# A change to a kernel

A Trainium2 kernel in Tile for eight cores. Each change is traced through the code before it is run; then its result is given, and at the end why.

## The reference

~~~python
import jax, jax.numpy as jnp
from jax import lax
import numpy as np
D_MODEL = 2048
BATCH = 1
SEQ = 512
DEPTH = 1
D_MIX = D_MODEL
WIDTH_A = D_MIX // 2
WIDTH_B = D_MIX - WIDTH_A
CHUNK = 128
HEADS_A = 8
DH_A = WIDTH_A // HEADS_A
HEADS_B = 16
DH_B = WIDTH_B // HEADS_B
Q_BLOCK = 128
EPS = 1e-6
SPLIT_SIZES = (WIDTH_A, WIDTH_A, WIDTH_A, WIDTH_B, WIDTH_B, WIDTH_B, WIDTH_B, HEADS_B)
D_IN = sum(SPLIT_SIZES)
kernel_name = "hybrid_gmlp_forgetting_attn_block"
def _split_points(sizes):
    pts, acc = [], 0
    for s in sizes[:-1]:
        acc += s
        pts.append(acc)
    return pts
def rms_norm(x, g):
    xf = x.astype(jnp.float32)
    y = xf * lax.rsqrt(jnp.mean(xf * xf, axis=-1, keepdims=True) + EPS)
    return (y * g.astype(jnp.float32)).astype(x.dtype)
def layer_norm(x, g, b):
    xf = x.astype(jnp.float32)
    mu = jnp.mean(xf, axis=-1, keepdims=True)
    xc = xf - mu
    var = jnp.mean(xc * xc, axis=-1, keepdims=True)
    y = xc * lax.rsqrt(var + EPS) * g.astype(jnp.float32) + b.astype(jnp.float32)
    return y.astype(x.dtype)
def chunked_spatial_gating(u, v, ln_g, ln_b, w_s, b_s):
    bsz, s, _ = v.shape
    n = s // CHUNK
    v = layer_norm(v, ln_g, ln_b)
    vc = v.reshape(bsz, n, CHUNK, HEADS_A, DH_A)
    causal = jnp.tril(jnp.ones((CHUNK, CHUNK), dtype=bool))
    w = jnp.where(causal[None], w_s, jnp.zeros_like(w_s))
    mixed = jnp.einsum('hts,bnshd->bnthd', w, vc) + b_s.T[None, None, :, :, None]
    return u * mixed.reshape(bsz, s, WIDTH_A)
def forgetting_attention(q, k, v, f_logit, b_f):
    bsz, s, _ = q.shape
    nb = s // Q_BLOCK
    to_heads = lambda t: t.reshape(bsz, s, HEADS_B, DH_B).transpose(0, 2, 1, 3)
    q, k, v = to_heads(q), to_heads(k), to_heads(v)
    log_f = jax.nn.log_sigmoid(f_logit.astype(jnp.float32) + b_f.astype(jnp.float32))
    F = jnp.cumsum(log_f, axis=1).transpose(0, 2, 1)
    qb = q.reshape(bsz, HEADS_B, nb, Q_BLOCK, DH_B).transpose(2, 0, 1, 3, 4)
    Fb = F.reshape(bsz, HEADS_B, nb, Q_BLOCK).transpose(2, 0, 1, 3)
    k_pos = jnp.arange(s)
    scale = DH_B ** -0.5
    def block(args):
        qi, Fi, i = args
        q_pos = i * Q_BLOCK + jnp.arange(Q_BLOCK)
        logits = jnp.einsum('bhqd,bhkd->bhqk', qi, k).astype(jnp.float32) * scale
        logits = logits + (Fi[..., :, None] - F[..., None, :])
        logits = jnp.where(q_pos[:, None] >= k_pos[None, :], logits, -jnp.inf)
        p = jax.nn.softmax(logits, axis=-1)
        return jnp.einsum('bhqk,bhkd->bhqd', p.astype(v.dtype), v)
    out = lax.map(block, (qb, Fb, jnp.arange(nb)))
    return out.transpose(1, 0, 3, 2, 4).reshape(bsz, s, WIDTH_B)
def setup_float32(seed: int = 0) -> dict:
    key = jax.random.key(0)
    ks = jax.random.split(key, 16)
    f32 = jnp.float32
    nrm = lambda k, shape: jax.random.normal(k, shape, dtype=f32)
    row_scale = (1.0 / jnp.sqrt(jnp.arange(1, CHUNK + 1, dtype=f32)))[None, None, :, None]
    b_f = jnp.linspace(1.0, 5.0, HEADS_B, dtype=f32)[None, :] + 0.1 * nrm(ks[11], (DEPTH, HEADS_B))
    return {
        "x": nrm(ks[0], (BATCH, SEQ, D_MODEL)),
        "c": nrm(ks[1], (BATCH, D_MODEL)),
        "norm_g": 1.0 + 0.1 * nrm(ks[2], (DEPTH, D_MODEL)),
        "w_ada": nrm(ks[3], (DEPTH, D_MODEL, 3 * D_MODEL)) * D_MODEL ** -0.5,
        "b_ada": 0.01 * nrm(ks[4], (DEPTH, 3 * D_MODEL)),
        "w_in": nrm(ks[5], (DEPTH, D_MODEL, D_IN)) * D_MODEL ** -0.5,
        "ln_v_g": 1.0 + 0.1 * nrm(ks[6], (DEPTH, WIDTH_A)),
        "ln_v_b": 0.01 * nrm(ks[7], (DEPTH, WIDTH_A)),
        "w_s": nrm(ks[8], (DEPTH, HEADS_A, CHUNK, CHUNK)) * row_scale,
        "b_s": 1.0 + 0.1 * nrm(ks[9], (DEPTH, HEADS_A, CHUNK)),
        "b_f": b_f,
        "w_out": nrm(ks[10], (DEPTH, D_MIX, D_MODEL)) * D_MIX ** -0.5,
        "final_g": 1.0 + 0.1 * nrm(ks[12], (D_MODEL,)),
    }
def reference_float32(x, c, norm_g, w_ada, b_ada, w_in, ln_v_g, ln_v_b, w_s, b_s, b_f, w_out, final_g):
    cond = jax.nn.silu(c)
    pts = _split_points(SPLIT_SIZES)
    for l in range(DEPTH):
        mod = cond @ w_ada[l] + b_ada[l]
        shift, scale, gate = jnp.split(mod, 3, axis=-1)
        h = rms_norm(x, norm_g[l]) * (1.0 + scale[:, None, :]) + shift[:, None, :]
        z = h @ w_in[l]
        u_a, v_a, g_a, q_b, k_b, v_b, g_b, f_b = jnp.split(z, pts, axis=-1)
        y_a = chunked_spatial_gating(jax.nn.gelu(u_a, approximate=False),
                                     jax.nn.gelu(v_a, approximate=False),
                                     ln_v_g[l], ln_v_b[l], w_s[l], b_s[l]) * jax.nn.silu(g_a)
        y_b = forgetting_attention(q_b, k_b, v_b, f_b, b_f[l]) * jax.nn.silu(g_b)
        y = jnp.concatenate([y_a, y_b], axis=-1) @ w_out[l]
        x = x + gate[:, None, :] * y
    return rms_norm(x, final_g)
_drawn_inputs = setup_float32
def setup_float32(seed=0):
    import zlib
    import numpy as np
    out = dict(_drawn_inputs(seed))
    spreads = {}
    factors = {'b_ada': 4.974, 'ln_v_b': 8.0}
    for name, (base, spread) in spreads.items():
        noise = np.random.default_rng([zlib.crc32(name.encode()), seed]).standard_normal(out[name].shape)
        drawn = base * np.exp(spread * noise) if base else spread * noise
        out[name] = __import__('jax').numpy.asarray(drawn.astype(out[name].dtype))
    for name, factor in factors.items():
        out[name] = (out[name] * factor).astype(out[name].dtype)
    return out
def setup_inputs():
    return {k: jnp.asarray(v).astype(jnp.bfloat16) for k, v in setup_float32(0).items()}
def reference(**inputs):
    out = reference_float32(**{k: v.astype(jnp.float32) for k, v in inputs.items()})
    return jax.tree.map(lambda v: v.astype(jnp.bfloat16), out)
~~~

## The kernel

This version passes the check below.

~~~python
from contextlib import ExitStack
from concourse import mybir
import concourse.bass as bass
from concourse.kernels.custom_comms.operand import DstId, remote_transfer
from concourse.kernels.custom_comms.subchip_allgather import plan
from concourse.libnrt import PhysicalAddress
bf = mybir.dt.bfloat16
f32 = mybir.dt.float32
i32 = mybir.dt.int32
ACT = mybir.ActivationFunctionType
ALU = mybir.AluOpType
AX = mybir.AxisListType
ET = mybir.EngineType
PS = bass.MemoryType.PSUM
EPS = 1e-6
NEG = -1.0e30
def input_shard_spec():
    r = ("core_a", "core_b", "hbm")
    return {
        "c": (None, r),
        "w_ada": (None, r, None),
        "ln_v_g": (None, r),
        "ln_v_b": (None, r),
        "w_s": (None, r, None, None),
        "b_s": (None, r, None),
        "b_f": (None, r),
        "w_out": (None, None, r),
        "final_g": (r,),
    }
def kernel(tc, ins, outs):
    nc = tc.nc
    x, c, w_ada, b_ada, w_in = ins["x"], ins["c"], ins["w_ada"], ins["b_ada"], ins["w_in"]
    out = outs[0]
    V, S, T, G, D = nc.vector, nc.scalar, nc.tensor, nc.gpsimd, nc.sync
    dep = lambda a, b: tc.add_manual_dep(
        a.ins, b.ins.name, mybir.DependencyInfo(mybir.DependencyClass.Sync, mybir.DependencyReason.DATA), reason="order")
    with ExitStack() as es:
        sb = es.enter_context(tc.tile_pool(name="sb", bufs=1))
        rot = es.enter_context(tc.tile_pool(name="rot", bufs=2))
        rot3 = es.enter_context(tc.tile_pool(name="rot3", bufs=4))
        pz = es.enter_context(tc.tile_pool(name="pz", bufs=4, space=PS))
        pq = es.enter_context(tc.tile_pool(name="pq", bufs=2, space=PS))
        pt = es.enter_context(tc.tile_pool(name="pt", bufs=1, space=PS))
        pm = es.enter_context(tc.tile_pool(name="pm", bufs=1, space=PS))
        def t(shape, dt, name):
            return sb.tile(shape, dt, name=name)
        modr = t([128, 9, 32], f32, "modr")
        xq = [t([128, 4, 8, 64], bf, f"xq{q}") for q in range(4)]
        x1r = t([128, 2, 4, 2, 68], bf, "x1r")
        R01 = t([128, 2, 2, 256], bf, "R01")
        R2 = t([128, 2, 256], bf, "R2")
        R3 = t([128, 2, 256], bf, "R3")
        str_ = t([128, 8, 8], f32, "statr")
        gr = t([128, 8, 2], f32, "gater")
        yr = [t([128, 8, 2, 128], bf, f"yr{i}") for i in range(4)]
        fr = [t([128, 8, 129], f32, f"fr{i}") for i in range(3)]
        fr3 = [t([128, 8, 65], f32, f"frh{i}") for i in range(2)]
        ident = t([128, 128], bf, "ident")
        G.memset(ident[:], 0.0)
        G.affine_select(out=ident[:], in_=ident[:], compare_op=ALU.not_equal, fill=1.0, base=0,
                        pattern=[[-1, 128]], channel_multiplier=1)
        eps = t([128, 1], f32, "eps")
        G.memset(eps[:], EPS)
        ones = t([128, 128], f32, "ones")
        G.memset(ones[:], 1.0)
        triu = t([128, 128], f32, "triu")
        G.affine_select(out=triu[:], in_=ones[:], compare_op=ALU.is_ge, fill=0.0, base=0,
                        pattern=[[1, 128]], channel_multiplier=-1)
        mneg = t([128, 128], bf, "mneg")
        G.memset(mneg[:], 0.0)
        G.affine_select(out=mneg[:], in_=mneg[:], compare_op=ALU.is_ge, fill=NEG, base=0,
                        pattern=[[-1, 128]], channel_multiplier=1)
        idf = t([128, 128], f32, "idf")
        G.tensor_copy(out=idf[:], in_=ident[:])
        qa, ka = x1r[:, 0], x1r[:, 1]
        zx1 = t([128, 2, 4, 2, 68], bf, "zx1")
        G.memset(zx1[:], 8.0)
        scr = t([128, 4], f32, "scr")
        dummy = t([128, 512], bf, "dummy")
        G.memset(dummy[:], 0.0)
        es.enter_context(nc.allow_low_precision(reason="bf16 data path"))
        cc = es.enter_context(tc.collective(
            replica_groups=[list(range(8))],
            shared_outs=[modr[:, 0:8]] + [b[:] for b in (*xq, x1r, R01, R2, R3, str_, gr, *yr, *fr, *fr3)],
            sems=20))
        sems = list(cc.sems)
        def bcast(o, i, **kw):
            s = sems.pop(0)
            n = cc.remote_dma_broadcast_einops(o, i, remote_sem=s, **kw)
            trig = cc.last_trigger
            cc.wait_inc(s, n, acquire=[o])
            return trig
        def pairx(o, i):
            s = sems.pop(0)
            for arm in tc.SwitchCoreId([ET.Pool], n=128):
                me = plan(2, arm.node_id_4 & 1)[arm.pa.phys]
                tr_ = []
                for d, w in enumerate(me.writes):
                    pa = PhysicalAddress.from_phys(w.dst)
                    tr_.append(remote_transfer(dst_ids=[DstId(rid=pa.rid, pnc=pa.pnc)], dma_engine_mask=w.engines,
                                               remote_sem=s.sem, src=i[:, d], dst=o[:, me.rank]))
                cc.remote_dma_fused(tr_)
            cc.wait_inc(s, 16, acquire=[o])
        es.enter_context(tc.manual_schedule(engines={ET.PE, ET.Activation, ET.DVE, ET.SP}))
        chain = []
        def load(o, i, gate=4):
            d = D.dma_start(out=o, in_=i)
            if len(chain) >= gate:
                dep(d, chain[-gate])
            chain.append(d)
            return d
        pid = D.partition_id()
        xown = t([64, 2048], bf, "xown")
        D.dma_start(out=xown[:], in_=x[0, bass.ds(pid * 64, 64), :])
        cc2 = t([128, 2], bf, "cc2")
        pack = t([64, 128], bf, "pack")
        wada = [t([128, 2, 2, 1024], bf, f"wada{s}") for s in range(2)]
        wadg = t([128, 2, 2048], bf, "wadg")
        ada_src = w_ada[0, :, 0:4096].rearrange("(k p) (g h c) -> p h k g c", p=128, g=2, h=2)
        S.dma_start(out=wada[0][:, 0, 0], in_=ada_src[:, 0, 0, 0])
        S.dma_start(out=cc2[:], in_=c[0, :].rearrange("(k p) -> p k", p=128))
        S.dma_start(out=wada[0][:, 0, 1], in_=ada_src[:, 0, 0, 1])
        S.activation(out=scr[:, 0:1], in_=eps[:], func=ACT.Gelu)
        load(wada[0][:, 1], ada_src[:, 0, 1])
        D.dma_start(out=pack[0:48, :], in_=b_ada[0, :].rearrange("(k p) -> k p", p=128))
        D.dma_start(out=pack[48:64, :], in_=ins["norm_g"][0, :].rearrange("(k p) -> k p", p=128))
        bsT = t([128, 1], bf, "bsT")
        lng = t([128, 128], bf, "lng")
        lnb = t([128, 128], bf, "lnb")
        bfb = t([128, 2], bf, "bfb")
        wsn = t([128, 128], bf, "wsn")
        fgb = t([128, 256], bf, "fgb")
        w1 = t([128, 16, 386], bf, "w1")
        w2 = t([128, 16, 512], bf, "w2")
        par = pid % 2
        wr = w_in[0].rearrange("(k p) c -> p k c", p=128)
        fsrc = w_in[0, :, bass.ds(pid * 2 + 7168, 2)].rearrange("(k p) c -> p k c", p=128)
        o1 = pid * 128 + par * 896 + 3072
        o2 = pid * 128 + par * 1920
        o3 = pid * 128 + par * 896 + 5120
        ova = pid * 128 + 1024
        def ld1(k, n, flip=False):
            ps_ = [(256, 128, ova), (0, 256, o1)]
            for d, w, o in (ps_[::-1] if flip else ps_):
                load(w1[:, k:k + n, d:d + w], wr[:, k:k + n, bass.ds(o, w)])
        def ld2(k, n):
            for d, o in ((0, o2), (256, o3)):
                load(w2[:, k:k + n, d:d + 256], wr[:, k:k + n, bass.ds(o, 256)])
        load(wada[1][:, 0], ada_src[:, 1, 0])
        load(wada[1][:, 1], ada_src[:, 1, 1])
        ld1(0, 4)
        load(w1[:, :, 384:386], fsrc)
        la = chain[-2]
        D.dma_start(out=bfb[:], in_=ins["b_f"][0, :].unsqueeze(0).to_broadcast([128, 2]))
        lb = []
        ld1(4, 4)
        lb.append(chain[-1])
        ld1(8, 4)
        lb.append(chain[-1])
        ld1(12, 4, True)
        lb.append(chain[-1])
        nw2 = len(chain)
        ld2(0, 4)
        D.dma_start(out=wsn[:], in_=ins["w_s"][0, 0])
        D.dma_start(out=bsT[:], in_=ins["b_s"][0, 0, :].unsqueeze(1))
        ld2(4, 4)
        lx = len(chain)
        ld2(8, 4)
        ld2(12, 4)
        lx = chain[lx:lx + 1]
        load(wadg[:], w_ada[0, :, 4096:6144].rearrange("(k p) c -> p k c", p=128))
        bgb = t([128, 256], bf, "bgb")
        wo = t([128, 16, 256], bf, "wo")
        xs = t([128, 4, 256], bf, "xs")
        D.dma_start(out=bgb[:], in_=b_ada[0, bass.ds(pid * 256 + 4096, 256)].unsqueeze(0).to_broadcast([128, 256]))
        D.dma_start(out=lng[:], in_=ins["ln_v_g"][0, :].unsqueeze(0).to_broadcast([128, 128]))
        D.dma_start(out=lnb[:], in_=ins["ln_v_b"][0, :].unsqueeze(0).to_broadcast([128, 128]))
        load(wo[:, 0:8], ins["w_out"][0, 0:1024].rearrange("(k p) c -> p k c", p=128))
        load(wo[:, 8:16], ins["w_out"][0, 1024:2048].rearrange("(k p) c -> p k c", p=128))
        load(xs[:], x[0, :, bass.ds(pid * 256, 256)].rearrange("(n p) c -> p n c", p=128))
        D.dma_start(out=fgb[:], in_=ins["final_g"][:].unsqueeze(0).to_broadcast([128, 256]))
        th = t([128, 2], f32, "th")
        ch = t([128, 2], f32, "ch")
        cO = t([128, 2], bf, "cO")
        S.activation(out=th[:], in_=cc2[:], func=ACT.Tanh, scale=0.5)
        V.tensor_scalar(out=ch[:], in0=cc2[:], scalar1=0.5, scalar2=None, op0=ALU.mult)
        V.scalar_tensor_tensor(out=cO[:], in0=th[:], scalar=1.0, in1=ch[:], op0=ALU.add, op1=ALU.mult)
        S.activation(out=scr[:, 1:2], in_=eps[:], func=ACT.Sqrt)
        xn = t([64, 2048], bf, "xn")
        sq = xn
        ssum = t([64, 2], f32, "ssum")
        rst = t([64, 1], f32, "rst")
        h0 = 1088
        S.activation(out=sq[:, 0:h0], in_=xown[:, 0:h0], func=ACT.Square, accum_out=ssum[:, 0:1])
        V.scalar_tensor_tensor(out=sq[:, h0:2048], in0=xown[:, h0:2048], scalar=1.0, in1=xown[:, h0:2048],
                               op0=ALU.mult, op1=ALU.mult, accum_out=ssum[:, 1:2])
        V.tensor_scalar(out=ssum[:, 1:2], in0=ssum[:, 1:2], scalar1=1.0 / 2048, scalar2=EPS, op0=ALU.mult, op1=ALU.add)
        S.activation(out=rst[:], in_=ssum[:, 0:1], func=ACT.Sqrt, scale=1.0 / 2048, bias=ssum[:, 1:2])
        V.reciprocal(out=rst[:], in_=rst[:])
        packT = t([128, 64], f32, "packT")
        ps = pt.tile([128, 64], bf, name="t")
        T.transpose(out=ps[:], in_=pack[:], identity=ident[0:64, 0:64])
        S.copy(out=packT[:], in_=ps[:])
        xnT = t([128, 16, 64], bf, "xnT")
        def own(q):
            V.tensor_scalar(out=xn[:, q * 512:(q + 1) * 512], in0=xown[:, q * 512:(q + 1) * 512],
                            scalar1=rst[:], scalar2=None, op0=ALU.mult)
            pp = pq.tile([128, 4, 64], bf, name="q")
            for k in range(4):
                T.transpose(out=pp[:, k, :], in_=xn[:, (q * 4 + k) * 128:(q * 4 + k + 1) * 128],
                            identity=ident[0:64, 0:64])
            return pp
        def own2(q, pp):
            tt = V.tensor_tensor(out=xnT[:, q * 4:(q + 1) * 4, :], in0=pp[:],
                            in1=packT[:, 48 + q * 4:52 + q * 4].unsqueeze(2).to_broadcast([128, 4, 64]), op=ALU.mult)
            return tt
        def xsend(q):
            return bcast(xq[q][:], xnT[:, q * 4:(q + 1) * 4, :], repeat="R p k t -> S p k R t")
        hT = t([128, 16, 512], bf, "hT")
        ms = t([128, 32], f32, "ms")
        def gemv(s):
            gp = pt.tile([128, 16], f32, name="t")
            for g in range(2):
                for j in range(8):
                    col = g * 8 + j
                    for kk in range(2):
                        T.matmul(out=gp[:, col:col + 1], lhsT=wada[s][:, kk, g, j * 128:(j + 1) * 128],
                                 rhs=cO[:, kk:kk + 1], start=(kk == 0), stop=(kk == 1))
            S.copy(out=ms[:, s * 16:(s + 1) * 16], in_=gp[:])
        def make_h(k):
            V.tensor_scalar(out=hT[:, k, :], in0=xq[k // 4][:, k % 4].rearrange("p r t -> p (r t)"),
                            scalar1=asc[:, k // 8, 8 + k % 8:9 + k % 8], scalar2=asc[:, k // 8, k % 8:k % 8 + 1], op0=ALU.mult, op1=ALU.add)
        def warm(n):
            wz = pt.tile([128, 512], f32, name="t")
            for _ in range(n):
                T.matmul(out=wz[:], lhsT=ident[:], rhs=dummy[:], start=True, stop=True)
        asc = t([128, 2, 16], f32, "asc")
        for s in range(2):
            G.tensor_copy(out=modr[:, 8, s * 16:s * 16 + 8], in_=packT[:, s * 8:8 + s * 8])
            G.tensor_scalar(out=modr[:, 8, s * 16 + 8:s * 16 + 16], in0=packT[:, 16 + s * 8:24 + s * 8], scalar1=1.0,
                            scalar2=None, op0=ALU.add)
        gemv(0)
        p0 = own(0)
        p1_ = own(1)
        gemv(1)
        own2(0, p0)
        xsend(0)
        bcast(modr[:, 0:8], ms[:], repeat="R p f -> S p R f")
        lx1 = own2(1, p1_)
        dep(lb[0], lx1)
        xsend(1)
        p2_ = own(2)
        dep(lb[1], own2(2, p2_))
        xsend(2)
        p3_ = own(3)
        dep(lb[2], own2(3, p3_))
        xsend(3)
        warm(6)
        V.tensor_reduce(out=asc[:].rearrange("p s f -> p (s f)"), in_=modr[:].rearrange("p r f -> p f r"), axis=AX.X,
                        op=ALU.add)
        make_h(0)
        make_h(1)
        z1 = [pz.tile([128, 512], f32, name="z") for _ in range(4)]
        def p1(k, n):
            T.matmul(out=z1[n][:, 0:386], lhsT=hT[:, k, n * 128:(n + 1) * 128], rhs=w1[:, k, :],
                     start=(k == 0), stop=False, skip_group_check=True)
        def p1c(g, lo, hi, n):
            for k in range(g * 4, g * 4 + 4):
                T.matmul(out=z1[n][:, lo:hi], lhsT=hT[:, k, n * 128:(n + 1) * 128], rhs=w1[:, k, lo:hi],
                         start=False, stop=(k == 15), skip_group_check=True)
        def p1k(k):
            for n in range(4):
                p1(k, n)
        p1k(0)
        make_h(2)
        make_h(3)
        p1k(1)
        p1k(2)
        p1k(3)
        parts = ((256, 386), (0, 256))
        for g in (1, 2):
            for k in range(4 * g, 4 * g + 4):
                make_h(k)
            for lo, hi in parts:
                for n in range(4):
                    p1c(g, lo, hi, n)
        for k in range(12, 16):
            make_h(k)
        va = t([128, 4, 128], f32, "va")
        vb = t([128, 4, 128], bf, "vb")
        st = t([128, 8], f32, "st")
        vsq = t([128, 128], bf, "vsq")
        fz = t([128, 4, 2], f32, "fz")
        S.activation(out=scr[:, 0:1], in_=eps[:], func=ACT.Gelu)
        for n in range(4):
            p1c(3, 0, 256, n)
            e = (S.copy if n % 2 else V.tensor_copy)(
                out=zx1[:, :, n, :, 0:64], in_=z1[n][:, 0:256].rearrange("p (d h c) -> p d h c", d=2, h=2))
        dep(lx[0], e)
        pairx(x1r[:], zx1[:])
        for n in range(4):
            p1c(3, 256, 386, n)
            V.tensor_tensor(out=fz[:, n], in0=z1[n][:, 384:386], in1=bfb[:], op=ALU.add)
            S.activation(out=va[:, n], in_=z1[n][:, 256:384], func=ACT.Gelu, accum_out=st[:, n:n + 1])
        for n in range(4):
            V.scalar_tensor_tensor(out=vsq[:], in0=va[:, n], scalar=1.0, in1=va[:, n], op0=ALU.mult, op1=ALU.mult,
                                   accum_out=st[:, 4 + n:5 + n])
        bcast(str_[:], st[:], repeat="R p f -> S p R f")
        z2 = {}
        def p2(k, n):
            if n not in z2:
                z2[n] = pz.tile([128, 512], f32, name="z")
            T.matmul(out=z2[n][:], lhsT=hT[:, k, n * 128:(n + 1) * 128], rhs=w2[:, k, :],
                     start=(k == 0), stop=(k == 15))
        def pair(*ks):
            for k in ks:
                p2(k, 0)
                p2(k, 1)
        fa = t([128, 8], f32, "fa")
        S.activation(out=fa[:], in_=fz[:].rearrange("p n h -> p (n h)"), func=ACT.Softplus, scale=-1.0)
        S.activation(out=scr[:, 1:2], in_=eps[:], func=ACT.Exp)
        qT = t([67, 2, 512], bf, "qT")
        kT = t([67, 2, 512], bf, "kT")
        def tr(src, h):
            ps = (pq if h else pt).tile([128, 512], bf, name="q" if h else "t")
            for n in range(4):
                T.transpose(out=ps[0:67, n * 128:(n + 1) * 128], in_=src[:, n, h, 0:67], identity=ident[:])
            if src is qa:
                V.tensor_scalar(out=qT[:, h, :], in0=ps[0:67, :], scalar1=0.125, scalar2=None, op0=ALU.mult)
            else:
                (S.copy if h else V.tensor_copy)(out=kT[:, h, :], in_=ps[0:67, :])
        pair(0, 1, 2)
        Fp = pm.tile([128, 512], f32, name="m")
        T.matmul(out=Fp[:, 0:8], lhsT=triu[:], rhs=fa[:], start=True, stop=False, skip_group_check=True)
        for m in range(3):
            T.matmul(out=Fp[:, 2 * m + 2:8], lhsT=ones[:],
                     rhs=fa[:, 2 * m:2 * m + 2].unsqueeze(1).to_broadcast([128, 3 - m, 2]),
                     start=False, stop=(m == 2), skip_group_check=True)
        pair(3)
        nF = t([128, 4, 2], f32, "nF")
        Fv = Fp[:, 0:8].rearrange("p (n h) -> p n h", h=2)
        V.tensor_copy(out=ka[:, :, :, 64], in_=Fv)
        V.tensor_tensor(out=nF[:], in0=Fv, in1=ka[:, :, :, 64], op=ALU.subtract)
        V.tensor_copy(out=ka[:, :, :, 65], in_=nF[:])
        V.tensor_tensor(out=ka[:, :, :, 66], in0=nF[:], in1=ka[:, :, :, 65], op=ALU.subtract)
        tr(qa, 0)
        tr(qa, 1)
        pair(4)
        tr(ka, 0)
        tr(ka, 1)
        gp = pt.tile([128, 16], f32, name="t")
        for j in range(16):
            for kk in range(2):
                T.matmul(out=gp[:, j:j + 1], lhsT=wadg[:, kk, j * 128:(j + 1) * 128],
                         rhs=cO[:, kk:kk + 1], start=(kk == 0), stop=(kk == 1))
        gms = t([128, 16], f32, "gms")
        V.tensor_copy(out=gms[:], in_=gp[:])
        bcast(gr[:], gms[:], rearrange="R p (S j) -> S p R j")
        wsT = t([128, 128], bf, "wsT")
        ps = pm.tile([128, 128], bf, name="m")
        T.transpose(out=ps[:], in_=wsn[:], identity=ident[:])
        V.tensor_copy(out=wsT[:], in_=ps[:])
        G.affine_select(out=wsT[:], in_=wsT[:], compare_op=ALU.is_ge, fill=0.0, base=0,
                        pattern=[[1, 128]], channel_multiplier=-1)
        PT = {}
        rs = {}
        Pt = {}
        sbk = []
        def score(i):
            n, h = units[i]
            L = (n + 1) * 128
            sp = sbk[i % 4]
            T.matmul(out=sp[:, 0:L], lhsT=qT[:, h, n * 128:L], rhs=kT[:, h, 0:L], start=True, stop=False,
                     skip_group_check=True)
            T.matmul(out=sp[:, n * 128:L], lhsT=ident[:], rhs=mneg[:], start=False, stop=True,
                     skip_group_check=True)
            nm = t([128, 1], f32, f"nm{n}{h}")
            V.tensor_reduce(out=nm[:], in_=sp[:, 0:L], axis=AX.X, op=ALU.max, negate=True)
            P = Pt[n, h] = rot3.tile([128, 512], bf, name="P")
            r = rs[n, h] = t([128, 1], f32, f"rs{n}{h}")
            S.activation(out=P[:, 0:L], in_=sp[:, 0:L], func=ACT.Exp, bias=nm[:], accum_out=r[:])
        def ptr(i):
            n, h = units[i]
            L = (n + 1) * 128
            P, r = Pt[n, h], rs[n, h]
            ptp = (pm if i % 2 else pt).tile([128, 512], bf, name="m" if i % 2 else "t")
            for m in range(n + 1):
                T.transpose(out=ptp[:, m * 128:(m + 1) * 128], in_=P[:, m * 128:(m + 1) * 128], identity=ident[:])
            p = PT[n, h] = t([128, 512], bf, f"PT{n}{h}")
            if h and n != 3:
                S.mul(p[:, 0:L], ptp[:, 0:L], 0.5)
            else:
                V.tensor_scalar(out=p[:, 0:L], in0=ptp[:, 0:L], scalar1=0.5, scalar2=None, op0=ALU.mult)
            V.reciprocal(out=r[:], in_=r[:])
        units = [(n, h) for n in (3, 2, 1, 0) for h in range(2)]
        sr = t([128, 8], f32, "sr")
        mu = t([128, 4], f32, "mu")
        var = t([128, 4], f32, "var")
        rv = t([128, 4], f32, "rv")
        hv = t([128, 4], f32, "hv")
        wv = t([128, 4], f32, "wv")
        vl = t([128, 4, 128], bf, "vl")
        def ln_a():
            V.tensor_reduce(out=sr[:], in_=str_[:].rearrange("p r f -> p f r"), axis=AX.X, op=ALU.add)
            G.tensor_scalar(out=mu[:], in0=sr[:, 0:4], scalar1=1.0 / 1024, scalar2=None, op0=ALU.mult)
            G.tensor_tensor(out=var[:], in0=mu[:], in1=mu[:], op=ALU.mult)
            G.tensor_scalar(out=hv[:], in0=sr[:, 4:8], scalar1=1.0 / 1024, scalar2=None, op0=ALU.mult)
            G.tensor_tensor(out=var[:], in0=hv[:], in1=var[:], op=ALU.subtract)
            G.tensor_scalar(out=var[:], in0=var[:], scalar1=0.0, scalar2=EPS, op0=ALU.max, op1=ALU.add)
        def ln_b():
            V.tensor_scalar(out=rv[:].bitcast(i32), in0=var[:].bitcast(i32), scalar1=1, scalar2=None,
                            op0=ALU.arith_shift_right)
            V.tensor_scalar(out=rv[:].bitcast(i32), in0=rv[:].bitcast(i32), scalar1=-1, scalar2=0x5F3759DF,
                            op0=ALU.mult, op1=ALU.add)
            G.tensor_scalar(out=hv[:], in0=var[:], scalar1=-0.5, scalar2=None, op0=ALU.mult)
            for _ in range(3):
                G.tensor_tensor(out=wv[:], in0=rv[:], in1=rv[:], op=ALU.mult)
                G.tensor_tensor(out=wv[:], in0=wv[:], in1=hv[:], op=ALU.mult)
                G.tensor_scalar(out=wv[:], in0=wv[:], scalar1=1.5, scalar2=None, op0=ALU.add)
                G.tensor_tensor(out=rv[:], in0=rv[:], in1=wv[:], op=ALU.mult)
        def ln_c():
            for n in range(4):
                G.tensor_scalar(out=va[:, n], in0=va[:, n], scalar1=mu[:, n:n + 1], scalar2=rv[:, n:n + 1],
                                op0=ALU.subtract, op1=ALU.mult)
        def ln_d():
            V.tensor_tensor(out=va[:], in0=va[:], in1=lng[:].unsqueeze(1).to_broadcast([128, 4, 128]), op=ALU.mult)
            V.tensor_tensor(out=vl[:], in0=va[:], in1=lnb[:].unsqueeze(1).to_broadcast([128, 4, 128]), op=ALU.add)
        ln_a()
        sbk += [pz.tile([128, 512], f32, name="z"), pz.tile([128, 512], f32, name="z")]
        sbk += [pq.tile([128, 512], f32, name="q"), pq.tile([128, 512], f32, name="q")]
        pair(5)
        score(0)
        score(1)
        pair(6)
        score(2)
        ln_b()
        ln_c()
        pair(7)
        score(3)
        ptr(0)
        pair(8)
        score(4)
        ptr(1)
        pair(9)
        score(5)
        ptr(2)
        pair(10)
        score(6)
        ptr(3)
        pair(11)
        score(7)
        S.activation(out=scr[:, 2:3], in_=eps[:], func=ACT.Gelu)
        ptr(4)
        pair(12)
        ptr(5)
        pair(13)
        ptr(6)
        pair(14)
        ptr(7)
        pair(15)
        mx = t([128, 512], f32, "mx")
        yT = [t([128, 2, 128], bf, f"yT{n}") for n in range(4)]
        ys = [t([128, 256], bf, f"y{n}") for n in range(4)]
        zs01 = t([128, 2, 2, 256], bf, "zs01")
        zs2 = t([128, 2, 256], bf, "zs2")
        zs3 = t([128, 2, 256], bf, "zs3")
        zs = [zs01[:, :, 0], zs01[:, :, 1], zs2[:], zs3[:]]
        R = [R01[:, :, 0], R01[:, :, 1], R2[:], R3[:]]
        sgs = {}
        def zev(n):
            z = z2[n][:].rearrange("p (x d c) -> p d x c", x=2, d=2)
            o = zs[n].rearrange("p d (x c) -> p d x c", x=2)
            (V.tensor_copy if n == 1 else S.copy)(out=o[:, :, 0], in_=z[:, :, 0])
            (V.tensor_copy if n in (1, 3) else S.copy)(out=o[:, :, 1], in_=z[:, :, 1])
        def ev(n):
            tg = rot.tile([128, 256], f32, name="tg")
            gu = t([128, 128], f32, f"gu{n}")
            sg = t([128, 2, 128], f32, f"sg{n}")
            S.activation(out=tg[:], in_=R[n][:, 1], func=ACT.Tanh, scale=0.5)
            S.activation(out=gu[:], in_=R[n][:, 0, 0:128], func=ACT.Gelu)
            V.scalar_tensor_tensor(out=sg[:].rearrange("p g c -> p (g c)"), in0=tg[:], scalar=1.0, in1=R[n][:, 1],
                                   op0=ALU.add, op1=ALU.mult)
            sgs[n] = (gu, sg)
        def ya(n):
            gu, sg = sgs[n]
            V.tensor_tensor(out=gu[:], in0=gu[:], in1=mx[:, n * 128:(n + 1) * 128], op=ALU.mult)
            V.tensor_tensor(out=ys[n][:, 0:128], in0=gu[:], in1=sg[:, 0], op=ALU.mult)
        def pv(n):
            o = pq.tile([128, 512], f32, name="q")
            for h in range(2):
                for m in range(n + 1):
                    T.matmul(out=o[:, h * 64:(h + 1) * 64], lhsT=PT[n, h][:, m * 128:(m + 1) * 128],
                             rhs=R[m][:, 0, 128 + h * 64:192 + h * 64], start=(m == 0), stop=(m == n))
            for h in range(2):
                V.scalar_tensor_tensor(out=ys[n][:, 128 + h * 64:192 + h * 64], in0=o[:, h * 64:(h + 1) * 64],
                                       scalar=rs[n, h][:], in1=sgs[n][1][:, 1, h * 64:(h + 1) * 64],
                                       op0=ALU.mult, op1=ALU.mult)
        def ytr(n):
            ps = pt.tile([128, 256], bf, name="t")
            for a in range(2):
                T.transpose(out=ps[:, a * 128:(a + 1) * 128], in_=ys[n][:, a * 128:(a + 1) * 128], identity=ident[:])
            V.tensor_copy(out=yT[n][:], in_=ps[:].rearrange("p (a t) -> p a t", a=2))
            bcast(yr[n][:], yT[n][:], repeat="R p a t -> S p R a t")
        def z2r(n, a, b):
            for k in range(a, b):
                p2(k, n)
        gate = t([128, 256], f32, "gate")
        def wmul(e, i, n):
            e.tensor_tensor(out=wo[:, i:i + n], in0=wo[:, i:i + n],
                            in1=gate[:].unsqueeze(1).to_broadcast([128, n, 256]), op=ALU.mult)
        zev(0)
        zev(1)
        pairx(R01[:], zs01[:])
        gsum = t([128, 2], f32, "gsum")
        V.tensor_reduce(out=gsum[:], in_=gr[:].rearrange("p r f -> p f r"), axis=AX.X, op=ALU.add)
        dg = t([128, 2, 128], f32, "dg")
        for j in range(2):
            V.tensor_scalar(out=dg[:, j], in0=idf[:], scalar1=gsum[:, j:j + 1], scalar2=None, op0=ALU.mult)
        z2r(2, 0, 4)
        grow = pm.tile([128, 512], f32, name="m")
        for j in range(2):
            T.matmul(out=grow[:, j * 128:(j + 1) * 128], lhsT=ones[:], rhs=dg[:, j], start=True, stop=True)
        V.tensor_tensor(out=gate[:], in0=grow[:, 0:256], in1=bgb[:], op=ALU.add)
        ln_d()
        for i in range(0, 16, 2):
            wmul(G, i, 2)
        z2r(2, 4, 10)
        mp = pq.tile([128, 512], f32, name="q")
        for n in range(4):
            T.matmul(out=mp[:, n * 128:(n + 1) * 128], lhsT=wsT[:], rhs=vl[:, n], start=True, stop=True)
        bs2 = t([128, 1], f32, "bs2")
        V.tensor_scalar(out=bs2[:], in0=bsT[:], scalar1=0.5, scalar2=None, op0=ALU.mult)
        S.activation(out=mx[:], in_=mp[:], func=ACT.Identity, scale=0.5, bias=bs2[:])
        z2r(2, 10, 16)
        ev(0)
        ev(1)
        zev(2)
        pairx(R2[:], zs2[:])
        pv(0)
        pv(1)
        ya(0)
        ya(1)
        z2r(3, 0, 6)
        ytr(0)
        z2r(3, 6, 8)
        ytr(1)
        z2r(3, 8, 16)
        zev(3)
        pairx(R3[:], zs3[:])
        ev(2)
        ya(2)
        pv(2)
        ops = {}
        def oproj(n, js):
            if n not in ops:
                ops[n] = pz.tile([128, 512], f32, name="z")
            for j in js:
                T.matmul(out=ops[n][:, 0:256], lhsT=yr[n][:, j % 8, j // 8, :], rhs=wo[:, j, :], start=(j == 0), stop=False)
            if js[-1] == 15:
                T.matmul(out=ops[n][:, 0:256], lhsT=ident[:], rhs=xs[:, n], start=False, stop=True)
        def oev(n):
            op = ops[n]
            snd = rot.tile([128, 129], f32, name="snd")
            junk = rot.tile([128, 256], f32, name="junk")
            S.activation(out=junk[:], in_=op[:, 0:256], func=ACT.Square, accum_out=snd[:, 128:129])
            V.tensor_tensor(out=snd[:, 0:128].bitcast(bf), in0=op[:, 0:256], in1=fgb[:], op=ALU.mult)
            bcast(fr[n][:], snd[:], repeat="R p f -> S p R f")
        def fin(n):
            sst = rot.tile([128, 1], f32, name="sst")
            V.tensor_reduce(out=sst[:], in_=fr[n][:, :, 128:129].rearrange("p r f -> p (r f)"), axis=AX.X, op=ALU.add)
            S.activation(out=sst[:], in_=sst[:], func=ACT.Sqrt, scale=1.0 / 2048, bias=eps[:])
            V.reciprocal(out=sst[:], in_=sst[:])
            o = xq[n][:].rearrange("p k r t -> p (k r t)").rearrange("p (r c) -> p r c", r=8)
            V.tensor_scalar(out=o, in0=fr[n][:, :, 0:128].bitcast(bf), scalar1=sst[:], scalar2=None, op0=ALU.mult)
            return D.dma_start(out=out[0, n * 128:(n + 1) * 128, :], in_=xq[n][:].rearrange("p k r t -> p (k r t)"))
        oproj(0, range(0, 5))
        ytr(2)
        oproj(0, range(5, 16))
        oev(0)
        ev(3)
        S.activation(out=scr[:, 3:4], in_=eps[:], func=ACT.Sqrt)
        ya(3)
        oproj(1, range(0, 10))
        pv(3)
        ytr(3)
        oproj(1, range(10, 16))
        oev(1)
        fin(0)
        oproj(2, range(16))
        oev(2)
        last = []
        for hf in range(2):
            op = pz.tile([128, 512], f32, name="z")
            c0 = hf * 128
            for j in range(16):
                T.matmul(out=op[:, 0:128], lhsT=yr[3][:, j % 8, j // 8, :], rhs=wo[:, j, c0:c0 + 128],
                         start=(j == 0), stop=False)
            T.matmul(out=op[:, 0:128], lhsT=ident[:], rhs=xs[:, 3, c0:c0 + 128], start=False, stop=True)
            snd = t([128, 65], f32, f"snh{hf}")
            junk = rot.tile([128, 256], f32, name="junk")
            S.activation(out=junk[:, 0:128], in_=op[:, 0:128], func=ACT.Square, accum_out=snd[:, 64:65])
            last.append(V.tensor_tensor(out=snd[:, 0:64].bitcast(bf), in0=op[:, 0:128], in1=fgb[:, c0:c0 + 128],
                                        op=ALU.mult))
            bcast(fr3[hf][:], snd[:], repeat="R p f -> S p R f")
            if hf == 0:
                dep(fin(1), last[0])
        dep(fin(2), last[1])
        sst = t([128, 2], f32, "sst3")
        for hf in range(2):
            V.tensor_reduce(out=sst[:, hf:hf + 1], in_=fr3[hf][:, :, 64:65].rearrange("p r f -> p (r f)"),
                            axis=AX.X, op=ALU.add)
        ss = t([128, 1], f32, "ss3")
        V.tensor_tensor(out=ss[:], in0=sst[:, 0:1], in1=sst[:, 1:2], op=ALU.add)
        S.activation(out=ss[:], in_=ss[:], func=ACT.Sqrt, scale=1.0 / 2048, bias=eps[:])
        V.reciprocal(out=ss[:], in_=ss[:])
        o = xq[3][:].rearrange("p k r t -> p (k r t)").rearrange("p (r h c) -> p r h c", r=8, h=2)
        for rr in range(2):
            for hf in range(2):
                V.tensor_scalar(out=o[:, rr * 4:rr * 4 + 4, hf], in0=fr3[hf][:, rr * 4:rr * 4 + 4, 0:64].bitcast(bf),
                                scalar1=ss[:], scalar2=None, op0=ALU.mult)
            (S if rr else D).dma_start(out=out[0, 384:512, rr * 1024:(rr + 1) * 1024],
                                       in_=xq[3][:].rearrange("p k r t -> p (k r t)")[:, rr * 1024:(rr + 1) * 1024])
~~~

## The check

Each version is built for the chip and then run in the instruction-level simulator with its race detector on. The run must end, and the outputs must be finite and agree with the reference within bounds. A version can fail by a data race, a semaphore race, a deadlock, NaN or inf, wrong values, a read of memory that it has not written, or a refusal by the build. The simulator fills memory that was never written with NaN and refuses most reads of bytes that still belong to an earlier tile. Tile gives a tile its slot at its first write; tiles of one tag take their slots in the order in which the code first writes them, while other ready work may be reordered; a deadlock over slots is found when the kernel is built.

## Change 1, to the kernel above

~~~diff
--- before.py
+++ after.py
@@ -44,7 +44,7 @@
         pm = es.enter_context(tc.tile_pool(name="pm", bufs=1, space=PS))
         def t(shape, dt, name):
             return sb.tile(shape, dt, name=name)
-        modr = t([128, 9, 32], f32, "modr")
+        modr = [t([128, 9, 16], f32, f"modr{s}") for s in range(2)]
         xq = [t([128, 4, 8, 64], bf, f"xq{q}") for q in range(4)]
         x1r = t([128, 2, 4, 2, 68], bf, "x1r")
         R01 = t([128, 2, 2, 256], bf, "R01")
@@ -81,8 +81,8 @@
         es.enter_context(nc.allow_low_precision(reason="bf16 data path"))
         cc = es.enter_context(tc.collective(
             replica_groups=[list(range(8))],
-            shared_outs=[modr[:, 0:8]] + [b[:] for b in (*xq, x1r, R01, R2, R3, str_, gr, *yr, *fr, *fr3)],
-            sems=20))
+            shared_outs=[b[:, 0:8] for b in modr] + [b[:] for b in (*xq, x1r, R01, R2, R3, str_, gr, *yr, *fr, *fr3)],
+            sems=21))
         sems = list(cc.sems)
         def bcast(o, i, **kw):
             s = sems.pop(0)
@@ -147,19 +147,15 @@
             for d, o in ((0, o2), (256, o3)):
                 load(w2[:, k:k + n, d:d + 256], wr[:, k:k + n, bass.ds(o, 256)])
         load(wada[1][:, 0], ada_src[:, 1, 0])
-        load(wada[1][:, 1], ada_src[:, 1, 1])
         ld1(0, 4)
+        la = [load(wada[1][:, 1], ada_src[:, 1, 1])]
+        ld1(4, 4, True)
+        la.append(chain[-1])
+        D.dma_start(out=bfb[:], in_=ins["b_f"][0, :].unsqueeze(0).to_broadcast([128, 2]))
         load(w1[:, :, 384:386], fsrc)
-        la = chain[-2]
-        D.dma_start(out=bfb[:], in_=ins["b_f"][0, :].unsqueeze(0).to_broadcast([128, 2]))
-        lb = []
-        ld1(4, 4)
-        lb.append(chain[-1])
-        ld1(8, 4)
-        lb.append(chain[-1])
+        ld1(8, 4, True)
+        la += chain[-2:]
         ld1(12, 4, True)
-        lb.append(chain[-1])
-        nw2 = len(chain)
         ld2(0, 4)
         D.dma_start(out=wsn[:], in_=ins["w_s"][0, 0])
         D.dma_start(out=bsT[:], in_=ins["b_s"][0, 0, :].unsqueeze(1))
@@ -217,7 +213,7 @@
         def xsend(q):
             return bcast(xq[q][:], xnT[:, q * 4:(q + 1) * 4, :], repeat="R p k t -> S p k R t")
         hT = t([128, 16, 512], bf, "hT")
-        ms = t([128, 32], f32, "ms")
+        ms = t([128, 2, 16], f32, "ms")
         def gemv(s):
             gp = pt.tile([128, 16], f32, name="t")
             for g in range(2):
@@ -226,7 +222,12 @@
                     for kk in range(2):
                         T.matmul(out=gp[:, col:col + 1], lhsT=wada[s][:, kk, g, j * 128:(j + 1) * 128],
                                  rhs=cO[:, kk:kk + 1], start=(kk == 0), stop=(kk == 1))
-            S.copy(out=ms[:, s * 16:(s + 1) * 16], in_=gp[:])
+            m = S.copy(out=ms[:, s], in_=gp[:])
+            if s:
+                dep(la[2], m)
+            bcast(modr[s][:, 0:8], ms[:, s], repeat="R p f -> S p R f")
+        def coef(s):
+            V.tensor_reduce(out=asc[:, s], in_=modr[s][:].rearrange("p r f -> p f r"), axis=AX.X, op=ALU.add)
         def make_h(k):
             V.tensor_scalar(out=hT[:, k, :], in0=xq[k // 4][:, k % 4].rearrange("p r t -> p (r t)"),
                             scalar1=asc[:, k // 8, 8 + k % 8:9 + k % 8], scalar2=asc[:, k // 8, k % 8:k % 8 + 1], op0=ALU.mult, op1=ALU.add)
@@ -236,54 +237,53 @@
                 T.matmul(out=wz[:], lhsT=ident[:], rhs=dummy[:], start=True, stop=True)
         asc = t([128, 2, 16], f32, "asc")
         for s in range(2):
-            G.tensor_copy(out=modr[:, 8, s * 16:s * 16 + 8], in_=packT[:, s * 8:8 + s * 8])
-            G.tensor_scalar(out=modr[:, 8, s * 16 + 8:s * 16 + 16], in0=packT[:, 16 + s * 8:24 + s * 8], scalar1=1.0,
-                            scalar2=None, op0=ALU.add)
-        gemv(0)
+            G.tensor_copy(out=modr[s][:, 8, 0:8], in_=packT[:, s * 8:8 + s * 8])
+            G.tensor_scalar(out=modr[s][:, 8, 8:16], in0=packT[:, 16 + s * 8:24 + s * 8], scalar1=1.0, scalar2=None,
+                            op0=ALU.add)
         p0 = own(0)
-        p1_ = own(1)
-        gemv(1)
         own2(0, p0)
         xsend(0)
-        bcast(modr[:, 0:8], ms[:], repeat="R p f -> S p R f")
-        lx1 = own2(1, p1_)
-        dep(lb[0], lx1)
+        gemv(0)
+        p1_ = own(1)
+        dep(la[0], own2(1, p1_))
         xsend(1)
-        p2_ = own(2)
-        dep(lb[1], own2(2, p2_))
-        xsend(2)
-        p3_ = own(3)
-        dep(lb[2], own2(3, p3_))
-        xsend(3)
         warm(6)
-        V.tensor_reduce(out=asc[:].rearrange("p s f -> p (s f)"), in_=modr[:].rearrange("p r f -> p f r"), axis=AX.X,
-                        op=ALU.add)
+        coef(0)
         make_h(0)
         make_h(1)
         z1 = [pz.tile([128, 512], f32, name="z") for _ in range(4)]
-        def p1(k, n):
-            T.matmul(out=z1[n][:, 0:386], lhsT=hT[:, k, n * 128:(n + 1) * 128], rhs=w1[:, k, :],
-                     start=(k == 0), stop=False, skip_group_check=True)
-        def p1c(g, lo, hi, n):
-            for k in range(g * 4, g * 4 + 4):
+        def p1c(ks, lo, hi, n):
+            for k in ks:
                 T.matmul(out=z1[n][:, lo:hi], lhsT=hT[:, k, n * 128:(n + 1) * 128], rhs=w1[:, k, lo:hi],
-                         start=False, stop=(k == 15), skip_group_check=True)
+                         start=(k == 0 and lo == 0), stop=(k == 15),
+                         skip_group_check=True)
         def p1k(k):
             for n in range(4):
-                p1(k, n)
+                p1c([k], 0, 384, n)
         p1k(0)
+        p2_ = own(2)
         make_h(2)
         make_h(3)
         p1k(1)
+        own2(2, p2_)
+        xsend(2)
+        p3_ = own(3)
         p1k(2)
         p1k(3)
-        parts = ((256, 386), (0, 256))
-        for g in (1, 2):
-            for k in range(4 * g, 4 * g + 4):
-                make_h(k)
-            for lo, hi in parts:
-                for n in range(4):
-                    p1c(g, lo, hi, n)
+        for k in range(4, 8):
+            make_h(k)
+        own2(3, p3_)
+        gemv(1)
+        dep(xsend(3), la[3])
+        for lo, hi in ((0, 256), (256, 384)):
+            for n in range(4):
+                p1c(range(4, 8), lo, hi, n)
+        coef(1)
+        for k in range(8, 12):
+            make_h(k)
+        for lo, hi in ((0, 256), (256, 384)):
+            for n in range(4):
+                p1c(range(8, 12), lo, hi, n)
         for k in range(12, 16):
             make_h(k)
         va = t([128, 4, 128], f32, "va")
@@ -291,17 +291,29 @@
         st = t([128, 8], f32, "st")
         vsq = t([128, 128], bf, "vsq")
         fz = t([128, 4, 2], f32, "fz")
+        S.activation(out=scr[:, 0:1], in_=eps[:], func=ACT.Softplus)
+        fa = t([128, 8], f32, "fa")
+        for n in range(4):
+            p1c(range(16), 384, 386, n)
+            V.tensor_tensor(out=fz[:, n], in0=z1[n][:, 384:386], in1=bfb[:], op=ALU.add)
+        S.activation(out=fa[:], in_=fz[:].rearrange("p n h -> p (n h)"), func=ACT.Softplus, scale=-1.0)
         S.activation(out=scr[:, 0:1], in_=eps[:], func=ACT.Gelu)
         for n in range(4):
-            p1c(3, 0, 256, n)
+            p1c(range(12, 16), 0, 256, n)
             e = (S.copy if n % 2 else V.tensor_copy)(
                 out=zx1[:, :, n, :, 0:64], in_=z1[n][:, 0:256].rearrange("p (d h c) -> p d h c", d=2, h=2))
         dep(lx[0], e)
         pairx(x1r[:], zx1[:])
+        Fp = pm.tile([128, 512], f32, name="m")
+        T.matmul(out=Fp[:, 0:8], lhsT=triu[:], rhs=fa[:], start=True, stop=False, skip_group_check=True)
+        for m in range(3):
+            T.matmul(out=Fp[:, 2 * m + 2:8], lhsT=ones[:],
+                     rhs=fa[:, 2 * m:2 * m + 2].unsqueeze(1).to_broadcast([128, 3 - m, 2]),
+                     start=False, stop=(m == 2), skip_group_check=True)
         for n in range(4):
-            p1c(3, 256, 386, n)
-            V.tensor_tensor(out=fz[:, n], in0=z1[n][:, 384:386], in1=bfb[:], op=ALU.add)
+            p1c(range(12, 16), 256, 384, n)
             S.activation(out=va[:, n], in_=z1[n][:, 256:384], func=ACT.Gelu, accum_out=st[:, n:n + 1])
+        S.activation(out=scr[:, 1:2], in_=eps[:], func=ACT.Exp)
         for n in range(4):
             V.scalar_tensor_tensor(out=vsq[:], in0=va[:, n], scalar=1.0, in1=va[:, n], op0=ALU.mult, op1=ALU.mult,
                                    accum_out=st[:, 4 + n:5 + n])
@@ -316,9 +328,6 @@
             for k in ks:
                 p2(k, 0)
                 p2(k, 1)
-        fa = t([128, 8], f32, "fa")
-        S.activation(out=fa[:], in_=fz[:].rearrange("p n h -> p (n h)"), func=ACT.Softplus, scale=-1.0)
-        S.activation(out=scr[:, 1:2], in_=eps[:], func=ACT.Exp)
         qT = t([67, 2, 512], bf, "qT")
         kT = t([67, 2, 512], bf, "kT")
         def tr(src, h):
@@ -330,12 +339,6 @@
             else:
                 (S.copy if h else V.tensor_copy)(out=kT[:, h, :], in_=ps[0:67, :])
         pair(0, 1, 2)
-        Fp = pm.tile([128, 512], f32, name="m")
-        T.matmul(out=Fp[:, 0:8], lhsT=triu[:], rhs=fa[:], start=True, stop=False, skip_group_check=True)
-        for m in range(3):
-            T.matmul(out=Fp[:, 2 * m + 2:8], lhsT=ones[:],
-                     rhs=fa[:, 2 * m:2 * m + 2].unsqueeze(1).to_broadcast([128, 3 - m, 2]),
-                     start=False, stop=(m == 2), skip_group_check=True)
         pair(3)
         nF = t([128, 4, 2], f32, "nF")
         Fv = Fp[:, 0:8].rearrange("p (n h) -> p n h", h=2)
@@ -348,14 +351,6 @@
         pair(4)
         tr(ka, 0)
         tr(ka, 1)
-        gp = pt.tile([128, 16], f32, name="t")
-        for j in range(16):
-            for kk in range(2):
-                T.matmul(out=gp[:, j:j + 1], lhsT=wadg[:, kk, j * 128:(j + 1) * 128],
-                         rhs=cO[:, kk:kk + 1], start=(kk == 0), stop=(kk == 1))
-        gms = t([128, 16], f32, "gms")
-        V.tensor_copy(out=gms[:], in_=gp[:])
-        bcast(gr[:], gms[:], rearrange="R p (S j) -> S p R j")
         wsT = t([128, 128], bf, "wsT")
         ps = pm.tile([128, 128], bf, name="m")
         T.transpose(out=ps[:], in_=wsn[:], identity=ident[:])
@@ -387,7 +382,7 @@
             for m in range(n + 1):
                 T.transpose(out=ptp[:, m * 128:(m + 1) * 128], in_=P[:, m * 128:(m + 1) * 128], identity=ident[:])
             p = PT[n, h] = t([128, 512], bf, f"PT{n}{h}")
-            if h and n != 3:
+            if h and n == 2:
                 S.mul(p[:, 0:L], ptp[:, 0:L], 0.5)
             else:
                 V.tensor_scalar(out=p[:, 0:L], in0=ptp[:, 0:L], scalar1=0.5, scalar2=None, op0=ALU.mult)
@@ -441,6 +436,14 @@
         pair(8)
         score(4)
         ptr(1)
+        gp = pt.tile([128, 16], f32, name="t")
+        for j in range(16):
+            for kk in range(2):
+                T.matmul(out=gp[:, j:j + 1], lhsT=wadg[:, kk, j * 128:(j + 1) * 128],
+                         rhs=cO[:, kk:kk + 1], start=(kk == 0), stop=(kk == 1))
+        gms = t([128, 16], f32, "gms")
+        V.tensor_copy(out=gms[:], in_=gp[:])
+        bcast(gr[:], gms[:], rearrange="R p (S j) -> S p R j")
         pair(9)
         score(5)
         ptr(2)
@@ -453,9 +456,19 @@
         ptr(4)
         pair(12)
         ptr(5)
+        gate = t([128, 256], f32, "gate")
+        gsum = t([128, 2], f32, "gsum")
+        V.tensor_reduce(out=gsum[:], in_=gr[:].rearrange("p r f -> p f r"), axis=AX.X, op=ALU.add)
+        dg = t([128, 2, 128], f32, "dg")
+        for j in range(2):
+            V.tensor_scalar(out=dg[:, j], in0=idf[:], scalar1=gsum[:, j:j + 1], scalar2=None, op0=ALU.mult)
         pair(13)
         ptr(6)
         pair(14)
+        grow = pm.tile([128, 512], f32, name="m")
+        for j in range(2):
+            T.matmul(out=grow[:, j * 128:(j + 1) * 128], lhsT=ones[:], rhs=dg[:, j], start=True, stop=True)
+        V.tensor_tensor(out=gate[:], in0=grow[:, 0:256], in1=bgb[:], op=ALU.add)
         ptr(7)
         pair(15)
         mx = t([128, 512], f32, "mx")
@@ -504,23 +517,13 @@
         def z2r(n, a, b):
             for k in range(a, b):
                 p2(k, n)
-        gate = t([128, 256], f32, "gate")
         def wmul(e, i, n):
             e.tensor_tensor(out=wo[:, i:i + n], in0=wo[:, i:i + n],
                             in1=gate[:].unsqueeze(1).to_broadcast([128, n, 256]), op=ALU.mult)
         zev(0)
         zev(1)
         pairx(R01[:], zs01[:])
-        gsum = t([128, 2], f32, "gsum")
-        V.tensor_reduce(out=gsum[:], in_=gr[:].rearrange("p r f -> p f r"), axis=AX.X, op=ALU.add)
-        dg = t([128, 2, 128], f32, "dg")
-        for j in range(2):
-            V.tensor_scalar(out=dg[:, j], in0=idf[:], scalar1=gsum[:, j:j + 1], scalar2=None, op0=ALU.mult)
         z2r(2, 0, 4)
-        grow = pm.tile([128, 512], f32, name="m")
-        for j in range(2):
-            T.matmul(out=grow[:, j * 128:(j + 1) * 128], lhsT=ones[:], rhs=dg[:, j], start=True, stop=True)
-        V.tensor_tensor(out=gate[:], in0=grow[:, 0:256], in1=bgb[:], op=ALU.add)
         ln_d()
         for i in range(0, 16, 2):
             wmul(G, i, 2)
@@ -544,11 +547,11 @@
         ytr(0)
         z2r(3, 6, 8)
         ytr(1)
+        ev(2)
+        ya(2)
         z2r(3, 8, 16)
         zev(3)
         pairx(R3[:], zs3[:])
-        ev(2)
-        ya(2)
         pv(2)
         ops = {}
         def oproj(n, js):
~~~

### Trace

1. The diff, in order.
 - `modr` [128,9,32] becomes two tiles [128,9,16]; `shared_outs` lists both; `sems` 20 to 21.
 - Load order on SP: `wada[1][:, 1]` moves after `ld1(0, 4)` as `la[0]`; `fsrc` moves after `ld1(4, 4, True)`; `la` ends with four loads.
 - `ms` becomes [128,2,16]; `gemv(s)` sends its own half and, for s=1, adds `dep(la[2], m)`; `coef(s)` is new.
 - The norm phase is interleaved: gemv(1), own(2) and own(3) are moved among the projection matmuls; `dep(xsend(3), la[3])` is new.
 - `p1c` takes `ks` and starts only at `k == 0 and lo == 0`; columns 384:386 become a separate 16-k pass.
 - Softplus, `fa` and `Fp` (tag "m") move up.
 - The gate GEMV (tag "t") moves after `ptr(1)`; `gsum`, `dg`, `grow` (tag "m") move before `ptr(7)`; the `ptr` engine choice changes.
 - `ev(2)` and `ya(2)` move before `z2r(3, 8, 16)`.

2. Semaphores. Does 21 match the pops? xsend takes 4, modr 2, str_ 1, gr 1, pairx 4 (x1r, R01, R2, R3), ytr 4, oev 3, fr3 2. The total is 21, each popped once, in the same code order on every core. It matches exactly.

3. `modr` contents. G writes `modr[s][:, 8, 0:8]` from `packT[:, 8s:8s+8]` (shift bias) and 8:16 from `packT[:, 16+8s:...]` plus 1. Gemv column g*8+j has g=0 shift and g=1 scale. `coef(s)` reduces `p f r`, 16 by 9, into `asc[:, s]`, which is [128,16]; `make_h` reads `asc[:, k//8, k%8]` as shift and 8+k%8 as scale. For k=0 it reads half 0, for k=8 half 1, and `coef(1)` precedes `make_h(8)` on DVE. Remote writes land in rows 0:8, the local one in row 8, so bytes are disjoint. Values agree with the old layout.

4. PSUM bits in z1. Each z1 tile is [128,512] fp32, one bank. At k=0 `p1c([0], 0, 384, n)` has start True; k=1 has start False and accumulates. Does the pass `p1c(range(16), 384, 386, n)` ever start? Its lo is 384, so start is False for all 16. The Trainium skill's PSUM page states that a first_mm clears the bits of the whole 2 KiB bank and that a write sets only the columns it addresses. The k=0 start cleared 384:386, and every later write before that pass stays within 0:384, so its k=0 matmul overwrites and k=1..15 add. No later start touches the bank: `p1c(range(12,16), 0, 256)` has k≥12. Every column gets each k once: 0:256 and 256:384 receive 0..3, 4..7, 8..11, 12..15; 384:386 receives 0..15. The never-written contents are overwritten rather than added.

5. z1 sharing. DVE reads `z1[n][:, 384:386]` between PE writes to the same tile. Tile's same-bank dependency tracking orders PE's later 0:256 writes after that read, and the ACT Gelu read follows `p1c(range(12,16), 256, 384, n)`. No collision is found.

6. Can SP's waits form a cycle? In `dep(a, b)` a waits for b. `la[0]` waits for own2(1): it needs own(1), behind gemv(0) on PE, which reads `wada[0]`; all of wada[0], xown and pack are queued before `la[0]`. `la[2]`, the first load of `ld1(8)`, waits for m, gemv(1)'s copy. Gemv(1) on PE stands behind p1k(0..3), which read `w1[:, 0:4, 0:384]`; those two loads precede `la[0]`. It reads wada[1], ending at `la[0]`, before `la[2]`. The chain la[2] → m → gemv(1) → la[0] → own2(1) ends.

7. DVE against PE in that phase. DVE: own2(1), coef(0), make_h 0 and 1, own(2) scaling, make_h 2 and 3, own2(2), own(3) scaling, make_h 4..7, own2(3), coef(1). PE: p1k(0), p2_ transposes, p1k(1), p3_ transposes, p1k(2), p1k(3), gemv(1). p2_ takes p0's "q" slot, freed by own2(0); p3_ takes p1_'s, freed by own2(1). make_h 4..7 waits for xq[1], sent before coef(0). own2(3) needs p3_. Each edge points backward.

8. `dep(xsend(3), la[3])`: does the Pool trigger hold up something la[3] needs? la[3] is behind la[2], behind m, and m is an ACT copy needing no Pool result issued after xsend(3). The modr[1] broadcast comes earlier in the code and shares no dependency with la[3]; even if Pool took the trigger first, la[3] still completes, since it waits only for m. The cross-core wait for xq[3] is reached by every core. The trigger object is what `bcast` already returned; whether it carries `.ins` is not printed, and no visible line contradicts it.

9. Later SP waits. `lx[0]` waits for e, the zx1 evacuation, which needs k=12..15 weights, fsrc and bfb; all are queued before `ld2(8, 4)`. No cycle.

10. Tags "t" and "m", one slot each. "t": packT, gemv(0), warm, gemv(1), tr(.,0) twice, ptr(0), gp, ptr(2), and so on. gp waits for ptr(0)'s DVE evacuation and is freed by the `gms` copy, which precedes ptr(2)'s evacuation on DVE. "m": Fp, wsT's ps, ptr(1), ptr(3), ptr(5), grow, ptr(7), later none. Fp is freed by three DVE reads that wait for x1r; wsT's transpose follows on PE. ptr(5), unit (1,1), now evacuates on DVE before gsum. grow's matmuls follow pair(14), and the gate add precedes ptr(7)'s evacuation. Orders agree on both engines.

11. gsum on DVE waits for every core's gms, issued back at ptr(1); no core's gms send depends on a peer's gsum. dg is written before grow reads it, bgb is loaded long before, and `wmul` reads `gate` after its write.

12. Softplus move. `fa` is declared and written before the Fp matmuls; fz[n] is complete for all four n before the activation. `scr` is a scratch cell, ordered on ACT. The third Fp argument is unchanged.

13. ev(2) earlier. R2 was sent by `pairx(R2[:], zs2[:])` well before, on both peers, and zev(2) precedes it, so ACT waiting at ev(2) before zev(3) cannot wait on a peer's zev(3). `tg` has two slots; ev(0)'s is released by its DVE reader. `mx` is written earlier. `pv(2)` still follows.

14. Forecast. No certain fault is found. The riskiest new access is columns 384:386 accumulated without any start, closed by the bank-wide clear at `start=(k == 0 and lo == 0)`; next is the SP wait chain, which ends at own2(1). The small remaining doubt is the manual dependency on the collective trigger. The version should pass.

Verdict before the run: it passes the check (chance of passing: 84 in 100).

### Result

The version passed the check.

## Why change 1 passed

A near version gave wrong values:

~~~text
AssertionError: relative error 3.112041e-01 > 2e-2
assert 0.31120407636967373 < 0.02
~~~

From that version to this one:

~~~diff
--- before.py
+++ after.py
@@ -155,7 +155,6 @@
         load(w1[:, :, 384:386], fsrc)
         ld1(8, 4, True)
-        la.append(chain[-2])
+        la += chain[-2:]
         ld1(12, 4, True)
-        la.append(chain[-2])
         ld2(0, 4)
         D.dma_start(out=wsn[:], in_=ins["w_s"][0, 0])
@@ -224,5 +223,7 @@
                         T.matmul(out=gp[:, col:col + 1], lhsT=wada[s][:, kk, g, j * 128:(j + 1) * 128],
                                  rhs=cO[:, kk:kk + 1], start=(kk == 0), stop=(kk == 1))
-            S.copy(out=ms[:, s], in_=gp[:])
+            m = S.copy(out=ms[:, s], in_=gp[:])
+            if s:
+                dep(la[2], m)
             bcast(modr[s][:, 0:8], ms[:, s], repeat="R p f -> S p R f")
         def coef(s):
@@ -255,7 +256,6 @@
             for k in ks:
                 T.matmul(out=z1[n][:, lo:hi], lhsT=hT[:, k, n * 128:(n + 1) * 128], rhs=w1[:, k, lo:hi],
-                         start=(k == 0 or lo == 384 and k == fks[0]), stop=(k == fks[-1] if lo == 384 else k == 15),
+                         start=(k == 0 and lo == 0), stop=(k == 15),
                          skip_group_check=True)
-        fks = list(range(16))
         def p1k(k):
             for n in range(4):
@@ -266,14 +266,14 @@
         make_h(3)
         p1k(1)
-        dep(la[2], own2(2, p2_))
+        own2(2, p2_)
         xsend(2)
+        p3_ = own(3)
         p1k(2)
-        p3_ = own(3)
         p1k(3)
         for k in range(4, 8):
             make_h(k)
-        dep(la[3], own2(3, p3_))
-        xsend(3)
+        own2(3, p3_)
         gemv(1)
+        dep(xsend(3), la[3])
         for lo, hi in ((0, 256), (256, 384)):
             for n in range(4):
@@ -295,5 +295,5 @@
         fa = t([128, 8], f32, "fa")
         for n in range(4):
-            p1c(fks, 384, 386, n)
+            p1c(range(16), 384, 386, n)
             V.tensor_tensor(out=fz[:, n], in0=z1[n][:, 384:386], in1=bfb[:], op=ALU.add)
         S.activation(out=fa[:], in_=fz[:].rearrange("p n h -> p (n h)"), func=ACT.Softplus, scale=-1.0)
@@ -465,9 +465,9 @@
         pair(13)
         ptr(6)
+        pair(14)
         grow = pm.tile([128, 512], f32, name="m")
         for j in range(2):
             T.matmul(out=grow[:, j * 128:(j + 1) * 128], lhsT=ones[:], rhs=dg[:, j], start=True, stop=True)
         V.tensor_tensor(out=gate[:], in0=grow[:, 0:256], in1=bgb[:], op=ALU.add)
-        pair(14)
         ptr(7)
         pair(15)
~~~

The place most likely to break is columns 384:386 of `z1`, now accumulated in a separate pass after the other columns hold sums for k=0 to 11. `start=(k == 0 and lo == 0)` gives each `z1` bank exactly one clearing matmul, the first one, `p1c([0], 0, 384, n)`. By the Trainium skill's PSUM page, that clear covers the bits of the whole 2 KiB bank. Later writes set only the columns they address. So the k=0 matmul of `p1c(range(16), 384, 386, n)` finds its bits clear and overwrites; the remaining fifteen add.

The near version had `start=(k == 0 or lo == 384 and k == fks[0])` with `fks = list(range(16))`. At k=0 with lo=384 it started a second time. That clears the bits of columns 0:384, while k=0 to 11 already sit there as partial sums. The next matmuls, `p1c(range(12, 16), 0, 256, n)` and the one for 256:384, then overwrite at k=12, so q/k and `v_a` keep only k=12 to 15. That gives finite, wrong values, in line with "relative error 3.112041e-01 > 2e-2". The other differing lines alter order only. The load gates end: `dep(la[2], m)` needs gemv(1), whose last weights arrive with `la[0]`, which waits on `own2(1, p1_)` and, through the gate in `load`, on the earlier load of `wada[0][:, 1]`.

On a chip. No chip run of this version is shown, and a pass in the simulator leaves that open.

The trace in hindsight. The forecast was right, and step 4 decided it: one start per bank, bits of 384:386 left clear until their own pass. Two steps hold false statements. Step 10 says "Fp is freed by three DVE reads that wait for x1r"; only two instructions read it, through `Fv`: the `V.tensor_copy` into `ka[:, :, :, 64]` and the subtraction into `nF`; the second subtraction reads `nF` and `ka[:, :, :, 65]`. Step 8 says that the `modr[1]` broadcast "shares no dependency with la[3]"; the broadcast reads `ms[:, 1]`, which `m` writes, and `la[3]` stands behind `m` too. Step 8 also says of `la[3]` that "it waits only for m"; `load` gates it on the fourth load before it in `chain` as well. None of this changes the outcome. Step 8 left open whether the trigger carries `.ins`; the passing build settles that, along with the load-gate cycle.

To carry over. When some columns of a PSUM bank are split into a later accumulation pass, check that no matmul of that pass carries a start while other columns of the same bank × quadrant still hold partial sums, and that the bank's first start left the late columns' bits clear.
